# A change to a kernel

A Trainium2 kernel in Tile. Each change is traced through the code before it is run; then its result is given, and at the end why.

## The inputs

From the reference program:

~~~python
D_MODEL = 1024
BATCH = 1
SEQ = 512
DEPTH = 2
GRID_W = 64
CTX_LEN = 256
N_MIXERS = 3
Q_BLOCK = 128
ROPE_THETA = 10000.0
NORM_EPS = 1e-6
N_MOD = 6
MLA_HEADS = 8
MLA_Q_LORA = 512
MLA_KV_LORA = 256
MLA_NOPE = 128
MLA_ROPE = 64
MLA_V = 128
CONV_WIDTH = 3
CONV_DIM = D_MODEL
GQA_HEADS = 16
GQA_KV_HEADS = 8
GQA_HEAD_DIM = 128
MOE_GROUPS = 4
MOE_EXPERTS_PER_GROUP = 8
MOE_EXPERTS = MOE_GROUPS * MOE_EXPERTS_PER_GROUP
MOE_TOP_K = 2
MOE_FF = 512
MOE_BLOCK = 128
kernel_name = "hybrid_mla_conv_gqa_hier_moe_dit"
~~~

The reference program's inputs, by name, type and shape:

~~~text
x: float32 [1, 512, 1024]
c: float32 [1, 1024]
ctx: float32 [1, 256, 1024]
c_ctx: float32 [1024]
w_mod: float32 [2, 1024, 6144]
b_mod: float32 [2, 6144]
norm_mix_g: float32 [2, 1024]
norm_ffn_g: float32 [2, 1024]
mla_w_dq: float32 [1, 1024, 512]
mla_g_q: float32 [1, 512]
mla_w_uq: float32 [1, 512, 1536]
mla_w_dkv: float32 [1, 1024, 320]
mla_g_kv: float32 [1, 256]
mla_w_ukv: float32 [1, 256, 2048]
mla_w_o: float32 [1, 1024, 1024]
conv_w_in: float32 [1, 1024, 3072]
conv_w: float32 [1, 3, 1024]
conv_w_out: float32 [1, 1024, 1024]
gqa_w_qkv: float32 [0, 1024, 4096]
gqa_q_norm_g: float32 [0, 128]
gqa_k_norm_g: float32 [0, 128]
gqa_w_o: float32 [0, 2048, 1024]
moe_w_group: float32 [2, 1024, 4]
moe_b_group: float32 [2, 4]
moe_w_expert: float32 [2, 1024, 32]
moe_b_expert: float32 [2, 32]
moe_w_gate: float32 [2, 32, 1024, 512]
moe_w_up: float32 [2, 32, 1024, 512]
moe_w_down: float32 [2, 32, 512, 1024]
final_norm_g: float32 [1024]
~~~

## The kernel

This version passes the check below. Parts that the changes do not touch are left out, as marked.

~~~python
from contextlib import ExitStack
import numpy as np
import concourse.bass as bass
import concourse.tile as tile
from concourse import mybir
from concourse._compat import with_exitstack
F32 = mybir.dt.float32
F32R = mybir.dt.float32r
BF16 = mybir.dt.bfloat16
I32 = mybir.dt.int32
AF = mybir.ActivationFunctionType
ALU = mybir.AluOpType
AX = mybir.AxisListType.X
PSUM = bass.MemoryType.PSUM
P = 128
D = 1024
SEQ = 512
CTX = 256
NKEY = CTX + SEQ
DEPTH = 2
GRID_W = 64
HEADS = 8
ROPE = 64
NOPE = 128
QL = 512
KVL = 256
EXPERTS = 32
GROUPS = 4
PER = 8
FF = 512
SLOTS = 64
# ... lines 32 to 34 left out
NTAB = 5
C_ID = 0
# ... lines 37 to 49 left out
def _constants():
# ... lines 51 to 67 left out
    for r in range(P):
        a, lo, i = (r % ROPE) // 32, (r % 32) < half, r % half
# ... lines 70 to 74 left out
def backbone(ctx: ExitStack, tc: tile.TileContext, A, out):
    nc = tc.nc
    sync, act, dve, pool, pe = nc.sync, nc.scalar, nc.vector, nc.gpsimd, nc.tensor
    keep = ctx.enter_context(tc.tile_pool(name="keep", bufs=1))
# ... lines 79 to 87 left out
    def split(hi, lo, src, lo_engine=dve):
# ... lines 89 to 112 left out
    ident = kc[:, C_ID:C_ID + P]
    iota = kc[:, C_IOTA:C_IOTA + SEQ]
    i8 = kc[:, C_I8:C_I8 + PER]
    ones = keep.tile([P, P], F32, name="ones")
    dve.memset(ones, 1.0)
    ones_b = keep.tile([P, P], BF16, name="ones_b")
    dve.memset(ones_b, 1.0)
    tri_b = keep.tile([P, P], BF16, name="tri_b")
    bcol = keep.tile([P, DEPTH, 6, 8], F32, name="bcol")
    gcol = keep.tile([P, 2, DEPTH, 8], F32, name="gcol")
    mcol = keep.tile([P, DEPTH, 6, 2, 8], F32, name="mcol")
    R = keep.tile([P, 4, EXPERTS, NTAB], BF16, name="R")
    posm = keep.tile([P, 4, EXPERTS], F32, name="posm")
    novi = keep.tile([1, EXPERTS], I32, name="novi")
    def mod_load(l, g, j):
        wt = wblk(f"wm{l}{g}{j}")
# ... lines 129 to 136 left out
        tps = psum.tile([P, 4, P], F32, tag="s1", name=f"mtp{l}{g}")
# ... lines 138 to 151 left out
    def mod_steps(psum, l, g):
# ... lines 153 to 155 left out
        def step(js):
            mps = psum.tile([P, 512], F32, tag="s1", name=f"mps{l}{g}{js[0]}")
            for j in js:
                mod_product(mps, mv[j], j, j == js[0], j == js[-1])
            m = mps.rearrange("k (p q) -> k p q", q=4)
            if js[0] == 0:
# ... lines 162 to 164 left out
            if js[-1] == 7:
                mod_finish(psum, l, g)
        return load, step
    def diag_rows(diag, col):
        dve.tensor_mul(diag.rearrange("k (p j) -> k p j", j=8),
                       ident.unsqueeze(2).to_broadcast([P, P, 8]),
                       col.unsqueeze(1).to_broadcast([P, P, 8]))
    def rstd_of(sp, ss, n, dim, name):
        v = sp.tile([P, n], F32, tag=f"rv{n}", bufs=2, name=name + "v")
        dve.tensor_scalar(v, ss, 1.0 / dim, EPS, op0=ALU.mult, op1=ALU.add)
        s = sp.tile([P, n], F32, tag=f"rs{n}", bufs=2, name=name + "s")
        act.activation(s, v, AF.Sqrt)
        r = sp.tile([P, n], F32, tag=f"rr{n}", bufs=4, name=name + "r")
        dve.reciprocal(r, s)
# ... lines 179 to 181 left out
        dve.tensor_scalar(t, t, -0.5, 1.5, op0=ALU.mult, op1=ALU.add)
        dve.tensor_mul(r, r, t)
        return r
    def sq_sum(dst, src, width, junk):
        act.activation(junk[:, :width], src, AF.Square, accum_out=dst)
    def transposed(tp, src):
        v = src.rearrange("t (p j) -> t j p", j=8)
        for j in range(8):
            pe.transpose(tp[:, j, :], v[:, j, :], ident)
    gates = {(l, e, i): None for l in range(DEPTH) for e in range(EXPERTS) for i in range(4)}
    downs = {}
    def load_gates(l, n, blk):
        e, h, w = n // 4, n % 4 // 2, ("moe_w_gate", "moe_w_up")[n % 2]
        if e < EXPERTS:
            b = blk(f"gu{l}_{n}", F32).rearrange("p (j f) -> p j f", j=4)
            sync.dma_start(b, A[w][l, e].rearrange("(p j) f -> p j f", j=8)[:, 4 * h:4 * h + 4, :])
            gates[l, e, n % 4] = b
    def load_down(l, e):
        if e < EXPERTS:
            downs[l, e] = []
            for h in range(2):
                b = wblk(f"d{l}_{e}_{h}").rearrange("p (q f) -> p q f", q=2)
                sync.dma_start(b, A["moe_w_down"][l, e][256 * h:256 * h + 256].rearrange("(q p) f -> p q f", q=2))
                downs[l, e].append(b)
    def wo_half(w, nm, dh, rawblk, blk):
        wv = w.rearrange("(k p) f -> p k f", p=P)
        raws, hi, lo, steps = [], [], [], []
        def load():
            for kh in range(2):
                raw = rawblk(f"wo{nm}{dh}{kh}")
                sync.dma_start(raw.rearrange("p (k f) -> p k f", k=4),
                               wv[:, 4 * kh:4 * kh + 4, dh * 512:(dh + 1) * 512])
                raws.append(raw)
        def make(kh, k):
            if k == 0:
                hi.append(blk(f"woh{nm}{dh}{kh}", F32R))
                lo.append(blk(f"wol{nm}{dh}{kh}", F32R))
            s = slice(k * 512, (k + 1) * 512)
            split(hi[kh][:, s], lo[kh][:, s], raws[kh][:, s], pool if k % 2 else dve)
        for kh in range(2):
# ... lines 222 to 228 stand in the diff
        gps = psum.tile([P, D], F32, tag="s2", name=f"g1ps{l}")
        for h in range(2):
            pe.matmul(gps[:, h * 512:(h + 1) * 512], ones, diag[:, h * 512:(h + 1) * 512], start=True, stop=True)
        act.copy(g1, gps)
        opt = big(f"opt{l}").rearrange("p (b f) -> p b f", b=4)
        n = 0
        for dh in range(2):
            wh, wl = halves[dh]
            for t in range(4):
                ps = psum.tile([P, 512], F32, tag="s1", name=f"op{l}{dh}{t}")
                for k in range(8):
# ... lines 240 to 245 stand in the diff
                xs = x[t][:, dh * 512:(dh + 1) * 512]
# ... lines 247 to 265 stand in the diff
            xn = hold["xn"][:, t % 2]
            ss = sp.tile([P, 1], F32, tag="ss1", bufs=4, name=f"fs{l}{t}")
# ... lines 268 to 291 stand in the diff
            def new(*shape):
                n = int(np.prod(shape))
                v = tb[:, at[0]:at[0] + n]
                at[0] += n
                if len(shape) == 2:
                    v = v.rearrange("p (a b) -> p a b", b=shape[1])
# ... lines 298 to 395 stand in the diff
            tA, tB = ozblk(f"mA{l}", F32), ozblk(f"mB{l}", F32)
            xTs = [tA[:, i * 1024:(i + 1) * 1024].rearrange("p (j s) -> p j s", j=8) for i in range(2)]
            yst = mp.tile([P, 2, 512], F32R, name=f"yst{l}")
            ohs = mp.tile([P, 512], F32R, name=f"ohs{l}")
            sl, hT = tB[:, :256], tB[:, 256:512]
            g2 = tB[:, 512:1024]
            xTo = tB[:, 1024:1536].rearrange("p (j s) -> p j s", s=SLOTS)
            ys = tB[:, 1536:2048]
            tab = mp.tile([P, EXPERTS + 1, 2], F32, name=f"tab{l}")
            tabh = mp.tile([P, EXPERTS, 2], F32, name=f"tabh{l}")
            sel = mp.tile([P, 2], F32, name=f"sel{l}")
            NB = 2
            def wgt(name, dt):
                return ozblk(name, dt) if int(name.split("_")[1]) % 11 > 8 else big(name, dt)
            def onehot(pos, first, nb, tag):
                pt = mp.tile([P, 4, nb, SLOTS], BF16, tag=f"pt{nb}", bufs=nb, name=f"pt{l}_{tag}")
                dve.tensor_tensor(pt, pos.unsqueeze(3).to_broadcast([P, 4, nb, SLOTS]),
                                  iota[:, first:first + SLOTS].unsqueeze(1).unsqueeze(1).to_broadcast([P, 4, nb, SLOTS]),
                                  op=ALU.is_equal)
                return pt
            def table(pt, r, nb, c0, tag):
                tb = psum.tile([P, nb, NTAB], F32, tag="xt", name=f"tb{l}_{tag}")
                for i in range(nb):
                    for t in range(4):
                        for h in range(2):
                            pe.matmul(tb[64 * h:64 * h + 64, i, :], pt[:, t, i, :], r[:, t, i, :],
                                      start=t == 0, stop=t == 3, tile_position=(0, 64 * h))
                cc = slice(c0, c0 + nb)
# ... lines 424 to 431 stand in the diff
                            pe.matmul(xt[:, j - js[0], :], part(t, w)[:, j, :], pt[:, t].rearrange("p i s -> p (i s)"),
                                      start=j == js[0] and t == 0 and w == 0, stop=j == js[-1] and t == 3 and w == 2)
                def out_():
                    for j in js:
                        act.activation(dst[:, j, :], xt[:, j - js[0], :], AF.Identity,
                                       bias=mcol[:, l, 3, 0, j:j + 1], scale=mcol[:, l, 4, 0, j:j + 1])
                if not evac:
                    return out_
                out_()
            def gate_up(xT, e, n, gu, between):
                c = FF * n // P
                for j in range(8):
                    for s in range(2):
                        w = gates[l, e, j // 4 * 2 + s]
                        for h in range(P // n):
                            pe.matmul(gu[n * h:n * h + n, s, :], xT[:, j, :n], w[:, j % 4, c * h:c * h + c],
                                      start=j == 0 and s == 0, stop=j == 7 and s == 1, tile_position=(0, n * h))
                    if j in between:
                        between[j]()
                act.activation(sl[:, :c], gu[:, 0, :], AF.Silu)
                dve.tensor_mul(sl[:, :c], sl[:, :c], gu[:, 1, :])
            def h_T(n, tag):
                c = FF * n // P
                tp = psum.tile([P, 256], F32, tag="ht", name=f"htp{l}_{tag}")[:, :c]
                for q in range(c // P):
                    pe.transpose(tp[:, q * P:(q + 1) * P], sl[:, q * P:(q + 1) * P], ident)
                act.copy(hT[:, :c], tp)
            def down(e, n, y):
                d = downs[l, e]
                for i in range(2):
                    for k in ((i, i + 2) if n == SLOTS else (i,)):
                        for h in range(2):
                            for u in (range(1) if n == SLOTS else range(2)):
                                at = 64 * h + n * u
                                s = k % 2 * P + k // 2 * 64 if n == SLOTS else n * (2 * u + k)
                                r = k // 2 if n == SLOTS else u
                                pe.matmul(y[at:at + n, :], hT[:, s:s + n], d[r][:, k % 2, 512 * h:512 * h + 512],
                                          start=k == 0, stop=k == (3 if n == SLOTS else 1), tile_position=(0, at))
            def weighted(y, tw, eng):
                dve.scalar_tensor_tensor(ys, y, tw[:, 1:2], g2, op0=ALU.mult, op1=ALU.mult)
                y0, y1 = yst[:, 0], yst[:, 1]
                act.copy(y0[:64], ys[:64])
                act.copy(y1[64:], ys[64:])
                dve.tensor_scalar(ohs, iota, tw[:, 0:1], None, op0=ALU.is_equal)
                eng.tensor_sub(y0[64:], ys[:64], y0[:64].bitcast(F32))
                eng.tensor_sub(y1[:64], ys[64:], y1[64:].bitcast(F32))
            def combine(ns, tag):
                for n in ns:
                    t, h = n // 2, n % 2
                    cps = psum.tile([P, 512], F32, tag="c", bufs=3, name=f"c{l}_{tag}_{n}")
# ... lines 482 to 484 left out
            def block(e, pos, first, tag):
                pt = onehot(pos, first, 1, tag)
                xr = psum.tile([P, 512], F32, tag="xt", name=f"xr{l}_{tag}")
                for t in range(4):
                    for w in range(3):
                        for h in range(2):
                            pe.matmul(xr[64 * h:64 * h + 64, :], pt[:, t, 0, :], part(t, w)[:, 4 * h:4 * h + 4, :],
                                      start=t == 0 and w == 0, stop=t == 3 and w == 2, tile_position=(0, 64 * h))
                act.copy(ys, xr)
                table(pt, R[:, :, e:e + 1, :], 1, EXPERTS, tag)
# ... lines 495 to 497 left out
                for j in range(4):
                    for h in range(2):
                        k = 4 * h + j
                        act.activation(xTo[:, k, :], tx[:, j, h], AF.Identity,
                                       bias=mcol[:, l, 3, 0, k:k + 1], scale=mcol[:, l, 4, 0, k:k + 1])
                slo, hTo = ys[:, :256], ys[:, 256:]
                for q in range(2):
                    c = slice(q * P, (q + 1) * P)
                    gu = psum.tile([P, 2, P], F32, tag="o" if q == 0 else "c", bufs=1 if q == 0 else 3, name=f"gu{l}_{tag}{q}")
                    for j in range(8):
                        j = 4 * (j % 2) + j // 2
                        for s in range(2):
                            for h in range(2):
                                pe.matmul(gu[64 * h:64 * h + 64, s], xTo[:, j, :],
                                          gates[l, e, j // 4 * 2 + s][:, j % 4, 256 * h + q * P:256 * h + (q + 1) * P],
                                          start=j == 0 and s == 0, stop=j == 7 and s == 1, tile_position=(0, 64 * h))
                    act.activation(slo[:, c], gu[:, 0], AF.Silu)
                    dve.tensor_mul(slo[:, c], slo[:, c], gu[:, 1])
                y = psum.tile([P, 512], F32, tag="ht", name=f"y{l}_{tag}")
                dve.tensor_scalar(ohs, iota, tab[:, EXPERTS, 0:1], None, op0=ALU.is_equal)
                for q in range(2):
                    c = slice(q * P, (q + 1) * P)
                    tp = psum.tile([P, P], F32, tag="xt", name=f"htp{l}_{tag}{q}")
                    pe.transpose(tp, slo[:, c], ident)
                    act.copy(hTo[:, c], tp)
                    for k in (q, q + 2):
                        for h in range(2):
                            pe.matmul(y[64 * h:64 * h + 64, :], hTo[:, q * P + k // 2 * 64:q * P + k // 2 * 64 + 64],
                                      downs[l, e][k // 2][:, k % 2, 512 * h:512 * h + 512],
                                      start=k == 0, stop=k == 3, tile_position=(0, 64 * h))
                y0, y1 = yst[:, 0], yst[:, 1]
                cs = [slice(q * 256, (q + 1) * 256) for q in range(2)]
                for c in cs:
                    dve.scalar_tensor_tensor(ys[:, c], y[:, c], tab[:, EXPERTS, 1:2], g2[:, c], op0=ALU.mult, op1=ALU.mult)
                    act.copy(y0[:64, c], ys[:64, c])
                    act.copy(y1[64:, c], ys[64:, c])
                for c in cs:
                    dve.tensor_sub(y0[64:, c], ys[:64, c], y0[:64, c].bitcast(F32))
                    dve.tensor_sub(y1[:64, c], ys[64:, c], y1[64:, c].bitcast(F32))
                for q, c in enumerate(cs):
                    for t in range(4):
                        cps = psum.tile([P, 2, 256], F32, tag="c", bufs=3, name=f"c{l}_{tag}_{t}{q}")
# ... lines 540 to 543 left out
            def overflow(e, nv):
                with tc.If(nv > 1):
                    block(e, posm[:, :, e:e + 1], SLOTS, f"o{e}")
                    with tc.If(nv > 2):
                        block(e, posm[:, :, e:e + 1], 2 * SLOTS, f"p{e}")
                        with tc.If(nv > 3):
                            po = mp.tile([P, 4, 1], F32, tag="po", name=f"po{l}_{e}")
                            dve.tensor_scalar_add(po, posm[:, :, e:e + 1], -float(2 * SLOTS))
                            with tc.For_i(3, nv, 1):
                                dve.tensor_scalar_add(po, po, -float(SLOTS))
                                block(e, po, 0, f"q{e}")
            pts = {}
            def tables(b):
                es = slice(b * NB, (b + 1) * NB)
                pts[b] = onehot(posm[:, :, es], 0, NB, f"b{b}")
                def rest():
                    table(pts[b], R[:, :, es, :], NB, b * NB, f"b{b}")
                    for g in range(4):
                        dve.tensor_copy(tabh[32 * g:32 * g + 32, es], tab[64 * (g // 2):64 * (g // 2) + 32, es])
# ... lines 563 to 578 stand in the diff
                b, i = e // NB, e % NB
                more, j0 = b + 1 < EXPERTS // NB, 4 * i
                between, rest = {}, []
                if more:
                    between[1] = lambda: fetch(pts[b + 1], xTs[(b + 1) % 2], range(j0, j0 + 2), f"b{b + 1}n{n}")
                if e:
                    between[3] = lambda: combine(range(3), f"{e - 1}n{n}")
                    between[5] = lambda: combine(range(3, 6), f"{e - 1}n{n}")
                gu = psum.tile([P, 2, 256], F32, tag="gu", name=f"gu{l}_{e}_{n}")[:, :, :FF * n // P]
                gate_up(xTs[b % 2][:, :, SLOTS * i:SLOTS * i + SLOTS], e, n, gu, between)
                dve.tensor_copy(sel, (tab if n == SLOTS else tabh)[:, e])
                if more:
                    evac = fetch(pts[b + 1], xTs[(b + 1) % 2], range(j0 + 2, j0 + 4), f"b{b + 1}n{n}", False)
                h_T(n, f"{e}n{n}")
                if more:
                    evac()
# ... lines 595 to 597 left out
            for e in range(EXPERTS):
                b = e // NB
                nv = nc.values_load(novi[0:1, e:e + 1], min_val=0, max_val=SEQ // SLOTS)
                y = psum.tile([P, 512], F32, tag="y", name=f"y{l}_{e}")
                with tc.If(nv > 0) as many:
                    expert(e, SLOTS, y)
                    overflow(e, nv)
                with many.Else():
                    expert(e, SLOTS // 2, y)
                if e % 2 and b + 2 < EXPERTS // NB:
                    tables(b + 2)()
                weighted(y, sel, pool)
                if e == EXPERTS - 1:
                    combine(range(8), e)
                for n in range(4 * e + 11, 4 * e + 15):
                    load_gates(l, n, wgt)
                load_down(l, e + 3)
    QW = NOPE + ROPE
    KW = KVL + ROPE
    scale = float(QW ** -0.5)
    st_ps = ExitStack()
    psum_ = st_ps.enter_context(tc.tile_pool(name="ps0", bufs=1, space=PSUM))
    class _PS:
        def __init__(self, p, n2, n1):
            self.p, self.n = p, {"s2": n2, "s1": n1}
        def tile(self, shape, dt, tag, name):
            return self.p.tile(shape, dt, tag=tag, name=name, bufs=self.n[tag])
    ps0 = _PS(psum_, 2, 4)
# ... lines 626 to 629 left out
    with tc.tile_pool(name="start", bufs=1) as sp:
        x0 = load_x("xa")
        cx = sp.tile([P, 2, D], F32, name="cx")
        sync.dma_start(cx, A["ctx"][0].rearrange("(t p) d -> p t d", p=P))
# ... lines 634 to 636 left out
        for h in range(2):
            raw = wblk(f"wdq{h}")
            sync.dma_start(raw.rearrange("p (j f) -> p j f", j=4),
                           A["mla_w_dq"][0].rearrange("(p j) f -> p j f", j=8)[:, 4 * h:4 * h + 4, :])
            wdq.append(raw)
        sync.dma_start(ks, A["consts"][:, C_KEEP:C_START])
        sync.dma_start(kq, A["consts"][:, C_START:])
        gq = sp.tile([P, QL], F32, name="gq")
# ... lines 645 to 655 left out
        mps = ps0.tile([P, 512], F32, tag="s1", name="mps00")
        xsrc = x0 + [cx[:, 0], cx[:, 1]]
        xn = [sp.tile([P, D], F32, tag="xn", bufs=2, name=f"xn{i}") for i in range(6)]
        for g in ((0, 1), (2, 3), (4, 5)):
            ss = sp.tile([P, 2], F32, tag="ss2", bufs=2, name=f"xss{g[0]}")
# ... lines 661 to 663 left out
            for i in g:
                dve.tensor_scalar_mul(xn[i], xsrc[i], r[:, i % 2:i % 2 + 1])
                tp = ps0.tile([P, 8, P], F32, tag="s2", name=f"xtp{i}")
# ... lines 667 to 682 left out
        def modulated(hi, lo, raw, l, r, j, eng=dve):
            dve.tensor_scalar(raw, raw, mcol[:, l, 1, r, j:j + 1], mcol[:, l, 0, r, j:j + 1], op0=ALU.mult, op1=ALU.add)
            split(hi, lo, raw, eng)
        cq = [ps0.tile([P, 512], F32, tag="s1", name=f"cq{i}") for i in range(4)]
# ... lines 687 to 712 left out
        def cq_norms():
            ss = sp.tile([P, 4], F32, name="cqss")
# ... lines 715 to 720 left out
        def cq_T(t):
            tp = ps0.tile([P, 4, P], F32, tag="s1", name=f"cqtp{t}")
# ... lines 723 to 739 left out
        def ckv_norm(p, os):
            ss = sp.tile([P, 2], F32, tag="ss2", bufs=2, name=f"ckss{p}")
# ... lines 742 to 767 left out
        def ckv_T(t):
            tp = ps0.tile([P, 2, P], F32, tag="s1", name=f"cktp{t}")
# ... lines 770 to 774 left out
        for p in range(3):
            ps = ps0.tile([P, 2, 512], F32, tag="s2", name=f"ckv{p}")
# ... lines 777 to 794 left out
    with tc.tile_pool(name="att", bufs=1) as sp:
# ... lines 796 to 799 left out
        oT = [None] * 4
# ... lines 801 to 824 left out
        def q_nope(h):
            uH, uL, _ = parts[h // 2]
            ps = ps0.tile([P, SEQ], F32, tag="s1", name=f"q{h}")
# ... lines 828 to 831 left out
        def q_rope(hp):
            uH, uL, _ = parts[hp]
            ps = ps0.tile([P, SEQ], F32, tag="s1", name=f"qrp{hp}")
# ... lines 835 to 843 left out
            sw = ps0.tile([P, SEQ], F32, tag="s1", name=f"sw{hp}")
# ... lines 845 to 857 left out
        def values(hp, ts_):
# ... lines 859 to 862 left out
            for t in ts_:
                ps = ps0.tile([P, 2, P], F32, tag="s1", name=f"v{hp}_{t}")
# ... lines 865 to 874 left out
                kps = ps0.tile([P, 512], F32, tag="s1", name=f"k{h}{lo_}")[:, :hi_ - lo_]
# ... lines 876 to 880 left out
        prob, pT = {}, {}
# ... lines 882 to 907 left out
        def prob_T(u):
# ... lines 909 to 914 left out
            for k3 in range(2):
                tp = ps0.tile([P, 3, P], F32, tag="s1", name=f"ptp{u}{k3}")
# ... lines 917 to 924 left out
            av = ps0.tile([P, 256], F32, tag="s1", name=f"av{f}")
# ... lines 926 to 932 left out
        hold = {}
        def rope_a(hp):
            hold[hp] = q_rope(hp)
        def rope_b(hp):
            q_swap(hp, *hold[hp])
# ... lines 938 to 952 left out
        steps = {lg: mod_steps(ps0, *lg) for lg in ((0, 1), (0, 2), (1, 0), (1, 1), (1, 2))}
        before = []
        for u in range(32):
            now, todo = todo[:(2, 2, 1, 1, 2, 1, 1, 1)[u % 8]], todo[(2, 2, 1, 1, 2, 1, 1, 1)[u % 8]:]
            for lg in steps:
                js = [j for l, g, j in before if (l, g) == lg]
                if js:
                    side[u].append(lambda f=steps[lg][1], js=js: f(js))
# ... lines 961 to 971 left out
        for u in range(32 + 1):
# ... lines 973 to 984 left out
            for f in side[u]:
                f()
            if u == 28:
                wo[0] = wo_half(A["mla_w_o"][0], 0, 0, wblk, wblk)
                wo[0][0]()
            if u >= 30:
                for f in wo[0][1][(u - 30) * 3:(u - 29) * 3]:
                    f()
        split(*attend(15))
    st_kv.close()
    bigp = ctx.enter_context(tc.tile_pool(name="big", bufs=12))
    def big(name, dt=F32):
        return bigp.tile([P, TILE * 4 // mybir.dt.size(dt)], dt, tag="blk", name=name)
# ... lines 998 to 1005 stand in the diff
                    f()
                if t == 3:
# ... lines 1008 to 1031 stand in the diff
            cw = sp.tile([P, 3, 8], F32, name="cw")
            with nc.allow_non_contiguous_dma(reason="3 x 1024 taps"):
                act.dma_start(cw, A["conv_w"][0].rearrange("w (m p) -> p w m", p=P))
            win = A["conv_w_in"][0].rearrange("(p j) f -> p j f", j=8)
            raws = {}
            def load_in(mq):
                for s in (1, 2, 0):
                    for h in range(2):
                        raw = wblk(f"wi{mq}{s}{h}")
                        sync.dma_start(raw.rearrange("p (j f) -> p j f", j=4),
                                       win[:, 4 * h:4 * h + 4, s * D + mq * 512:s * D + (mq + 1) * 512])
                        raws[mq, s, h] = raw.rearrange("p (j m c) -> p j m c", j=4, m=4)
            load_in(0)
            aH = [big(f"a1H{i}", F32R).rearrange("p (j t) -> p j t", j=4) for i in range(2)]
            aL = [big(f"a1L{i}", F32R).rearrange("p (j t) -> p j t", j=4) for i in range(2)]
            xT1 = [big(f"x1T{i}").rearrange("p (j t) -> p j t", j=4) for i in range(2)]
            xnb = [big(f"x1n{i}").rearrange("p (b f) -> p b f", b=2) for i in range(2)]
            for i in range(4):
                xn = xnb[i // 2][:, i % 2]
                ss = sp.tile([P, 1], F32, tag="ss1", bufs=4, name=f"yss{i}")
                sq_sum(ss, x1[i], D, xn)
                r = rstd_of(sp, ss, 1, D, f"yr{i}")
                dve.tensor_scalar_mul(xn, x1[i], r)
                tp = ps1.tile([P, 8, P], F32, tag="s2", name=f"ytp{i}")
                transposed(tp, xn)
                for h in range(2):
                    act.copy(xT1[h][:, :, i * P:(i + 1) * P], tp[:, 4 * h:4 * h + 4, :])
            ws_parts = {}
            def split_in(mm, s):
                w = big(f"wis{mm}{s}", F32R).rearrange("p (w j c) -> p w j c", w=2, j=8)
# ... lines 1062 to 1071 left out
            zT = [None] * 4
            wo1 = None
            for mm in range(8):
                if mm % 2 == 0:
                    zT[mm // 2] = ozblk(f"zT{mm // 2}").rearrange("p (w h t) -> p w h t", w=2, h=2)
                cps = {}
                for s in (1, 2, 0):
                    w = ws_parts[mm, s]
                    ps = ps1.tile([P, SEQ], F32, tag="s1", name=f"bcu{mm}{s}")
                    for j in range(8):
                        mm3(ps, w[:, 0, j], w[:, 1, j], aH[j // 4][:, j % 4, :], aL[j // 4][:, j % 4, :], j == 0, j == 7)
                    cps[s] = ps
# ... lines 1084 to 1087 left out
                if mm == 6:
                    wo1 = wo_half(A["conv_w_out"][0], 1, 0, wblk, wblk)
                    wo1[0]()
                if mm == 7:
                    for f in wo1[1]:
                        f()
                z = sp.tile([P, SEQ], F32, tag="z", name=f"z{mm}")
                act.copy(z, cps[1])
                cu = sp.tile([P, SEQ + 2], F32, tag="cu", name=f"cu{mm}")
                dve.memset(cu[:, 0:1], 0.0)
                dve.memset(cu[:, SEQ + 1:], 0.0)
                dve.tensor_mul(cu[:, 1:SEQ + 1], z, cps[2])
                dve.tensor_scalar_mul(z, cu[:, 0:SEQ], cw[:, 0, mm:mm + 1])
                dve.scalar_tensor_tensor(z, cu[:, 1:SEQ + 1], cw[:, 1, mm:mm + 1], z, op0=ALU.mult, op1=ALU.add)
                dve.scalar_tensor_tensor(z, cu[:, 2:SEQ + 2], cw[:, 2, mm:mm + 1], z, op0=ALU.mult, op1=ALU.add)
# ... lines 1103 to 1111 stand in the diff
        for t in range(4):
            if t % 2 == 0:
                ob = big(f"o{t}").rearrange("p (b f) -> p b f", b=2)
            o = ob[:, t % 2]
            ss = sp.tile([P, 1], F32, tag="ss1", bufs=4, name=f"oss{t}")
            sq_sum(ss, x1[t], D, o)
            r = rstd_of(sp, ss, 1, D, f"or{t}")
            dve.scalar_tensor_tensor(o, x1[t], r, fgr, op0=ALU.mult, op1=ALU.mult)
            sync.dma_start(out[0, t * P:(t + 1) * P, :], o)
_INS = ["x", "c", "ctx", "c_ctx", "w_mod", "b_mod", "norm_mix_g", "norm_ffn_g", "mla_w_dq", "mla_g_q", "mla_w_uq",
        "mla_w_dkv", "mla_g_kv", "mla_w_ukv", "mla_w_o", "conv_w_in", "conv_w", "conv_w_out", "moe_w_group",
        "moe_b_group", "moe_w_expert", "moe_b_expert", "moe_w_gate", "moe_w_up", "moe_w_down", "final_norm_g"]
_OUTS = [((1, SEQ, D), "float32")]
def kernel(**inputs):
# ... lines 1126 to 1129 left out
    for name in _INS:
        a = np.ascontiguousarray(inputs[name])
        arrays[f"in_{name}_dram"] = a
        args[name] = nc.dram_tensor(f"in_{name}_dram", a.shape, mybir.dt.from_np(a.dtype), kind="ExternalInput").ap()
    k = _constants()
    arrays["consts_dram"] = k
    args["consts"] = nc.dram_tensor("consts_dram", k.shape, F32, kind="ExternalInput").ap()
# ... lines 1137 to 1143 left out
~~~

## The check

Each version is built for the chip and then run in the instruction-level simulator with its race detector on. The run must end, and the outputs must be finite and agree with the reference within bounds. A version can fail by a data race, a semaphore race, a deadlock, NaN or inf, wrong values, a read of memory that it has not written, or a refusal by the build. The simulator fills memory that was never written with NaN and refuses most reads of bytes that still belong to an earlier tile. Tile gives a tile its slot at its first write; tiles of one tag take their slots in the order in which the code first writes them, while other ready work may be reordered; a deadlock over slots is found when the kernel is built. The race detector takes semaphore waits and drains, with what follows from them, as order. Queue order serves between TensorE's matmuls and transposes, except in the row-tile case below; on another engine it does not order a compute instruction's write after an earlier compute instruction's read, whatever the distance. It also counts as data races, when nothing orders them, two engines on one PSUM bank and 32-partition quadrant, reads included; two matmuls from different row tiles of one tiling mode into one bank and quadrant; and two Pool instructions in which different Q7 cores both read or both write the same 16 partitions, the cores being counted from each operand's start partition. A wait on an engine's compute instruction covers its earlier compute instructions. Most reads of SBUF or PSUM bytes last written under another tensor's name are refused, padding included.

## Change 1, to the kernel above

~~~diff
--- before.py
+++ after.py
@@ -222,7 +222,7 @@
             for k in range(4):
                 steps.append(lambda kh=kh, k=k: make(kh, k))
         return load, steps, hi, lo
-    def out_projection(psum, sp, l, hi, lo, halves, x, big, per_tile):
+    def out_projection(psum, sp, l, hi, lo, halves, x, big, within, per_tile):
         g1b = big(f"g1{l}")
         g1, diag = g1b[:, :D], g1b[:, D:]
         diag_rows(diag, mcol[:, l, 2, 0, :])
@@ -240,6 +240,8 @@
                     s = slice(k % 4 * 512, (k % 4 + 1) * 512)
                     mm3(ps, hi(k)[:, t * P:(t + 1) * P], lo(k)[:, t * P:(t + 1) * P],
                         wh[k // 4][:, s], wl[k // 4][:, s], k == 0, k == 7)
+                    if k == 6:
+                        within(dh, t)
                 tmp = opt[:, n % 4]
                 n += 1
                 dve.tensor_mul(tmp, ps, g1[:, dh * 512:(dh + 1) * 512])
@@ -247,19 +249,20 @@
                 dve.tensor_add(xs, xs, tmp)
                 per_tile(dh, t)
     def router_parts(psum, sp, l, x, big):
-        wr = sp.tile([P, 8, GROUPS + EXPERTS], F32, tag="wr", name=f"wr{l}")
+        NL = GROUPS + EXPERTS
+        wr = sp.tile([P, 8, NL], F32, tag="wr", name=f"wr{l}")
         act.dma_start(wr[:, :, :GROUPS], A["moe_w_group"][l].rearrange("(p j) f -> p j f", j=8))
         act.dma_start(wr[:, :, GROUPS:], A["moe_w_expert"][l].rearrange("(p j) f -> p j f", j=8))
-        bg = sp.tile([P, GROUPS], F32, tag="bg", name=f"bg{l}")
-        act.dma_start(bg, A["moe_b_group"][l].partition_broadcast(P))
-        be = sp.tile([P, EXPERTS], F32, tag="be", name=f"be{l}")
-        act.dma_start(be, A["moe_b_expert"][l].partition_broadcast(P))
-        lg = sp.tile([P, 4, GROUPS + EXPERTS], F32, tag="lg", name=f"lg{l}")
+        bias = sp.tile([P, NL], F32, tag="bge", name=f"bge{l}")
+        act.dma_start(bias[:, :GROUPS], A["moe_b_group"][l].partition_broadcast(P))
+        act.dma_start(bias[:, GROUPS:], A["moe_b_expert"][l].partition_broadcast(P))
+        lg = sp.tile([P, 4, NL], F32, tag="lg", name=f"lg{l}")
+        one_ = sp.tile([P, 1], F32, tag="one", name=f"one{l}")
         hold = {}
         fparts = [big(f"fp{l}{i}", BF16).rearrange("p (w f) -> p w f", w=4) for i in range(3)]
         def part(t, w):
             return (fparts[t][:, w] if t < 3 else fparts[w][:, 3]).rearrange("k (j p) -> k j p", j=8)
-        def one(t):
+        def norm(t):
             if t == 0:
                 hold["xn"] = big(f"xn{l}").rearrange("p (b f) -> p b f", b=2)
                 hold["fT"] = big(f"fT{l}").rearrange("p (b j t) -> p b j t", b=2, j=8)
@@ -268,24 +271,38 @@
             sq_sum(ss, x[t], D, xn)
             r = rstd_of(sp, ss, 1, D, f"fr{l}{t}")
             dve.tensor_scalar_mul(xn, x[t], r)
+            if t == 3:
+                act.activation(one_, ss, AF.Exp, scale=0.0)
         def parts_of(t):
             v = hold["xn"][:, t % 2].rearrange("k (p j) -> k j p", j=8)
+            eng = pool if t == 3 else dve
             for w in range(3):
-                act.copy(part(t, w), v)
+                if t == 3 and w == 0:
+                    act.copy(part(t, w), v)
+                else:
+                    eng.tensor_copy(part(t, w), v)
                 if w < 2:
-                    dve.tensor_sub(v, v, part(t, w))
-        def two(t):
+                    eng.tensor_sub(v, v, part(t, w))
+        def turn(t):
             xn, fT = hold["xn"][:, t % 2], hold["fT"][:, t % 2]
             tp = psum.tile([P, 8, P], F32, tag="s2", name=f"ftp{l}{t}")
             transposed(tp, xn)
             for j in range(8):
-                act.activation(fT[:, j], tp[:, j, :], AF.Identity,
-                               bias=mcol[:, l, 3, 0, j:j + 1], scale=mcol[:, l, 4, 0, j:j + 1])
-            ps = psum.tile([P, GROUPS + EXPERTS], F32, tag="s1", name=f"lgp{l}{t}")
+                m, b = mcol[:, l, 4, 0, j:j + 1], mcol[:, l, 3, 0, j:j + 1]
+                if j < 4:
+                    act.activation(fT[:, j], tp[:, j, :], AF.Identity, bias=b, scale=m)
+                else:
+                    dve.tensor_scalar(fT[:, j], tp[:, j, :], m, b, op0=ALU.mult, op1=ALU.add)
+        def logits(t):
+            fT = hold["fT"][:, t % 2]
+            ps = psum.tile([P, P], F32, tag="s1", name=f"lgp{l}{t}")
             for j in range(8):
-                pe.matmul(ps, fT[:, j, :], wr[:, j, :], start=j == 0, stop=j == 7)
-            act.copy(lg[:, t, :], ps)
-            parts_of(t)
+                pe.matmul(ps[:NL], wr[:, j, :], fT[:, j, :], start=j == 0, stop=j == 7)
+            lT = sp.tile([P, P], F32, tag="lT", name=f"lT{l}{t}")
+            act.copy(lT[:NL], ps[:NL])
+            pt = psum.tile([P, NL], F32, tag="s1", name=f"lgt{l}{t}")
+            pe.transpose(pt, lT[:NL], ident[:NL, :NL])
+            act.copy(lg[:, t, :], pt)
         def route():
             tb = big(f"rtmp{l}")
             at = [0]
@@ -298,98 +315,105 @@
                 elif len(shape) == 3:
                     v = v.rearrange("p (a b c) -> p a b c", b=shape[1], c=shape[2])
                 return v
-            def softmax(src, w):
-                m, e, s = new(4), new(4, w), new(4)
-                dve.tensor_reduce(m, src, axis=AX, op=ALU.max)
-                dve.tensor_sub(e, src, m.unsqueeze(2).to_broadcast([P, 4, w]))
-                act.activation(e, e, AF.Exp)
-                dve.tensor_reduce(s, e, axis=AX, op=ALU.add)
-                dve.reciprocal(s, s)
-                dve.tensor_mul(e, e, s.unsqueeze(2).to_broadcast([P, 4, w]))
-                return e
-            def first_max(v, w):
-                m, q, k, o = new(4), new(4, w), new(4), new(4, w)
-                dve.tensor_reduce(m, v, axis=AX, op=ALU.max)
-                dve.tensor_tensor(q, v, m.unsqueeze(2).to_broadcast([P, 4, w]), op=ALU.is_lt)
-                iw = i8[:, :w].unsqueeze(1).to_broadcast([P, 4, w])
-                dve.scalar_tensor_tensor(q, q, 100.0, iw, op0=ALU.mult, op1=ALU.add)
-                dve.tensor_reduce(k, q, axis=AX, op=ALU.min)
-                dve.tensor_tensor(o, iw, k.unsqueeze(2).to_broadcast([P, 4, w]), op=ALU.is_equal)
-                return o
-            def dot(a, b, w):
-                t, s = new(4, w), new(4)
-                dve.tensor_mul(t, a, b)
-                dve.tensor_reduce(s, t, axis=AX, op=ALU.add)
-                return s
-            gp = softmax(lg[:, :, :GROUPS], GROUPS)
-            gb = new(4, GROUPS)
-            dve.tensor_add(gb, gp, bg.unsqueeze(1).to_broadcast([P, 4, GROUPS]))
-            gh = first_max(gb, GROUPS)
-            gw = dot(gp, gh, GROUPS)
-            sel, eb = new(4, PER), new(4, PER)
-            big4 = new(4, PER, GROUPS)
-            ghb = gh.unsqueeze(2).to_broadcast([P, 4, PER, GROUPS])
-            dve.tensor_mul(big4, lg[:, :, GROUPS:].rearrange("p t (g e) -> p t e g", g=GROUPS), ghb)
-            dve.tensor_reduce(sel, big4, axis=AX, op=ALU.add)
-            big5 = new(4, PER, GROUPS)
-            dve.tensor_mul(big5, be.rearrange("p (g e) -> p e g", g=GROUPS).unsqueeze(1)
-                           .to_broadcast([P, 4, PER, GROUPS]), ghb)
-            dve.tensor_reduce(eb, big5, axis=AX, op=ALU.add)
-            ep = softmax(sel, PER)
-            dve.tensor_add(eb, eb, ep)
-            o1 = first_max(eb, PER)
-            dve.scalar_tensor_tensor(eb, o1, -1e30, eb, op0=ALU.mult, op1=ALU.add)
-            o2 = first_max(eb, PER)
-            oo = new(4, PER)
-            dve.tensor_add(oo, o1, o2)
-            asg, W = new(4, EXPERTS), new(4, EXPERTS)
+            def wide(v, w):
+                return v.unsqueeze(2).to_broadcast([P, v.shape[1], w])
+            def parts2(v):
+                return (v[:, :4 * GROUPS].rearrange("p (t g) -> p t g", g=GROUPS),
+                        v[:, 4 * GROUPS:].rearrange("p (t e) -> p t e", e=PER))
+            def tiled(v):
+                return v[:, :, :GROUPS], v[:, :, GROUPS:].rearrange("p t (g e) -> p t g e", g=GROUPS)
+            m = [new(4), new(4 * GROUPS)]
+            rs = new(4 + 4 * GROUPS)
+            rsum = [rs[:, :4], rs[:, 4:]]
+            prob, sc = new(4 * NL), new(4 * NL)
+            (gp, ep), (gs, es), lgs = parts2(prob), parts2(sc), tiled(lg)
+            gq, gh, gk = new(4, GROUPS), new(4, GROUPS), new(4)
+            q, o, k = new(4 * GROUPS, PER), [new(4 * GROUPS, PER), new(4 * GROUPS, PER)], m[1]
+            ie = i8.unsqueeze(1).to_broadcast([P, 4 * GROUPS, PER])
+            ig = i8[:, :GROUPS].unsqueeze(1).to_broadcast([P, 4, GROUPS])
+            def deep(v):
+                return v.rearrange("p (t g) e -> p t g e", g=GROUPS)
+            def each(f, *vs):
+                for i in range(2):
+                    f(i, (GROUPS, PER)[i], *[v[i] for v in vs])
+            dve.tensor_reduce(m[0], lgs[0], axis=AX, op=ALU.max)
+            dve.tensor_reduce(m[1].rearrange("p (t g) -> p t g", g=GROUPS), lgs[1], axis=AX, op=ALU.max)
+            dve.tensor_sub(gp, lgs[0], wide(m[0], GROUPS))
+            dve.tensor_sub(deep(ep), lgs[1], deep(wide(m[1], PER)))
+            act.activation(prob, prob, AF.Exp)
+            pr = (gp, ep)
+            each(lambda i, w, p: dve.tensor_reduce(rsum[i], p, axis=AX, op=ALU.add), pr)
+            dve.reciprocal(rs, rs)
+            each(lambda i, w, p: dve.tensor_mul(p, p, wide(rsum[i], w)), pr)
+            bt = bias.unsqueeze(1).to_broadcast([P, 4, NL])
+            dve.tensor_add(gs, gp, bt[:, :, :GROUPS])
+            dve.tensor_add(es.rearrange("p (t g) e -> p t (g e)", g=GROUPS), ep.rearrange("p (t g) e -> p t (g e)", g=GROUPS),
+                           bt[:, :, GROUPS:])
+            dve.tensor_reduce(m[0], gs, axis=AX, op=ALU.max)
+            dve.tensor_reduce(m[1], es, axis=AX, op=ALU.max)
+            dve.tensor_tensor(gq, gs, wide(m[0], GROUPS), op=ALU.is_lt)
+            dve.tensor_tensor(q, es, wide(m[1], PER), op=ALU.is_lt)
+            dve.scalar_tensor_tensor(gq, gq, 100.0, ig, op0=ALU.mult, op1=ALU.add)
+            dve.scalar_tensor_tensor(q, q, 100.0, ie, op0=ALU.mult, op1=ALU.add)
+            dve.tensor_reduce(gk, gq, axis=AX, op=ALU.min)
+            dve.tensor_reduce(k, q, axis=AX, op=ALU.min)
+            dve.tensor_tensor(gh, ig, wide(gk, GROUPS), op=ALU.is_equal)
+            dve.tensor_tensor(o[0], ie, wide(k, PER), op=ALU.is_equal)
+            dve.tensor_mul(gq, gp, gh)
+            dve.scalar_tensor_tensor(es, o[0], -1e30, es, op0=ALU.mult, op1=ALU.add)
+            dve.tensor_reduce(m[1], es, axis=AX, op=ALU.max)
+            dve.tensor_tensor(q, es, wide(m[1], PER), op=ALU.is_lt)
+            dve.scalar_tensor_tensor(q, q, 100.0, ie, op0=ALU.mult, op1=ALU.add)
+            dve.tensor_reduce(k, q, axis=AX, op=ALU.min)
+            dve.tensor_tensor(o[1], ie, wide(k, PER), op=ALU.is_equal)
+            dve.tensor_add(q, o[0], o[1])
+            asg = sp.tile([P, 4, EXPERTS], BF16, tag="asg", name=f"asg{l}")
             ghe = gh.unsqueeze(3).to_broadcast([P, 4, GROUPS, PER])
-            def spread(dst, src):
-                dve.tensor_mul(dst.rearrange("p t (g e) -> p t g e", g=GROUPS), ghe,
-                               src.unsqueeze(2).to_broadcast([P, 4, GROUPS, PER]))
-            spread(asg, oo)
-            asg_b = sp.tile([P, 4, EXPERTS], BF16, tag="asgb", name=f"asgb{l}")
-            dve.tensor_copy(asg_b, asg)
+            dve.tensor_mul(asg.rearrange("p t (g e) -> p t g e", g=GROUPS), deep(q), ghe)
             pp = psum.tile([P, 4, EXPERTS], F32, tag="s1", name=f"pp{l}")
             for t in range(4):
                 for u in range(t + 1):
-                    pe.matmul(pp[:, t, :], tri_b if u == t else ones_b, asg_b[:, u, :], start=u == 0, stop=u == t)
+                    pe.matmul(pp[:, t, :], tri_b if u == t else ones_b, asg[:, u, :], start=u == 0, stop=u == t)
             cp = psum.tile([1, EXPERTS], F32, tag="s1", name=f"cp{l}")
             for u in range(4):
-                pe.matmul(cp, ones_b[:, :1], asg_b[:, u, :], start=u == 0, stop=u == 3)
-            w1, w2 = dot(ep, o1, PER), dot(ep, o2, PER)
-            wsum = new(4)
-            dve.tensor_add(wsum, w1, w2)
-            dve.reciprocal(wsum, wsum)
-            wt, t2 = new(4, PER), new(4, PER)
-            for w, o, dst in ((w1, o1, wt), (w2, o2, t2)):
-                dve.tensor_mul(w, w, wsum)
-                dve.tensor_mul(w, w, gw)
-                dve.tensor_mul(dst, o, w.unsqueeze(2).to_broadcast([P, 4, PER]))
-            dve.tensor_add(wt, wt, t2)
-            spread(W, wt)
-            left = W
-            for q in range(3):
-                dve.tensor_copy(R[:, :, :, 2 + q], left)
-                if q < 2:
-                    nxt = new(4, EXPERTS)
-                    dve.tensor_sub(nxt, left, R[:, :, :, 2 + q])
-                    left = nxt
+                pe.matmul(cp, ones_b[:, :1], asg[:, u, :], start=u == 0, stop=u == 3)
+            dve.tensor_reduce(gk, gq, axis=AX, op=ALU.add)
+            w = [new(4, GROUPS), new(4, GROUPS)]
+            for i in range(2):
+                dve.tensor_mul(q, ep, o[i])
+                dve.tensor_reduce(w[i].rearrange("p t g -> p (t g)"), q, axis=AX, op=ALU.add)
             p1 = new(4, EXPERTS)
             dve.scalar_tensor_tensor(p1, pp, 1.0, asg, op0=ALU.add, op1=ALU.mult)
             dve.tensor_scalar_add(posm, p1, -1.0)
-            cmp = new(EXPERTS, PER)[:1]
             cs = new(EXPERTS)[:1]
-            dve.tensor_copy(cs, cp)
-            th = new(PER)[:1]
-            dve.tensor_scalar(th, i8[:1, :], float(SLOTS), 0.0, op0=ALU.mult, op1=ALU.add)
-            dve.tensor_scalar(th[:, :1], th[:, :1], 0.0, float(SLOTS // 2), op0=ALU.mult, op1=ALU.add)
-            dve.tensor_tensor(cmp, cs.unsqueeze(2).to_broadcast([1, EXPERTS, PER]),
-                              th.unsqueeze(1).to_broadcast([1, EXPERTS, PER]), op=ALU.is_gt)
-            dve.tensor_reduce(cs, cmp, axis=AX, op=ALU.add)
-            dve.tensor_copy(novi, cs)
-        return one, two, route, part
-    def moe(l, x, big, part):
+            act.copy(cs, cp)
+            def rest():
+                ws_ = new(4, GROUPS)
+                dve.tensor_add(ws_, w[0], w[1])
+                dve.reciprocal(ws_, ws_)
+                dve.tensor_mul(ws_, ws_, gh)
+                dve.tensor_mul(ws_, ws_, wide(gk, GROUPS))
+                for i in range(2):
+                    dve.tensor_mul(w[i], w[i], ws_)
+                    dve.tensor_mul(o[i], o[i], wide(w[i].rearrange("p t g -> p (t g)"), PER))
+                dve.tensor_add(q, o[0], o[1])
+                left = q.rearrange("p (t g) e -> p t (g e)", g=GROUPS)
+                for n in range(3):
+                    dve.tensor_copy(R[:, :, :, 2 + n], left)
+                    if n < 2:
+                        dve.tensor_sub(left, left, R[:, :, :, 2 + n])
+                cmp = new(EXPERTS, PER)[:1]
+                th = new(PER)[:1]
+                dve.tensor_scalar(th, i8[:1, :], float(SLOTS), 0.0, op0=ALU.mult, op1=ALU.add)
+                dve.tensor_scalar(th[:, :1], th[:, :1], 0.0, float(SLOTS // 2), op0=ALU.mult, op1=ALU.add)
+                dve.tensor_tensor(cmp, cs.unsqueeze(2).to_broadcast([1, EXPERTS, PER]),
+                                  th.unsqueeze(1).to_broadcast([1, EXPERTS, PER]), op=ALU.is_gt)
+                dve.tensor_reduce(cs, cmp, axis=AX, op=ALU.add)
+                dve.tensor_copy(novi, cs)
+                act.activation(cs, cs, AF.Silu)
+            return rest
+        return norm, parts_of, turn, logits, route, part
+    def moe(l, x, big, part, weights):
         with ExitStack() as st:
             psum = st.enter_context(tc.tile_pool(name=f"mps{l}", bufs=1, space=PSUM))
             mp = st.enter_context(tc.tile_pool(name=f"mp{l}", bufs=1))
@@ -424,8 +448,8 @@
                 dve.tensor_reduce(tab[:, cc, 0], tb[:, :, 0:2], axis=AX, op=ALU.add)
                 dve.tensor_scalar_add(tab[:, cc, 0], tab[:, cc, 0], 4096.0)
                 dve.tensor_reduce(tab[:, cc, 1], tb[:, :, 2:5], axis=AX, op=ALU.add)
-            def fetch(pt, dst, js, tag, evac=True):
-                xt = psum.tile([P, len(js), NB * SLOTS], F32, tag="xt", name=f"xt{l}_{tag}_{js[0]}")
+            def fetch(pt, dst, js, tag, evac=True, bank="xt"):
+                xt = psum.tile([P, len(js), NB * SLOTS], F32, tag=bank, name=f"xt{l}_{tag}_{js[0]}")
                 for j in js:
                     for t in range(4):
                         for w in range(3):
@@ -563,16 +587,19 @@
                 return rest
             rest = tables(0)
             for h in range(2):
-                fetch(pts[0], xTs[0], range(4 * h, 4 * h + 4), "b0")
+                fetch(pts[0], xTs[0], range(4 * h, 4 * h + 4), "b0", bank="xt" if h else "o")
+            weights()
             rest()
+            tables(1)()
             diag = big(f"g2d{l}")[:, :D]
             diag_rows(diag, mcol[:, l, 5, 0, :])
             gps = psum.tile([P, 512], F32, tag="c", bufs=3, name=f"g2ps{l}")
-            for h in range(2):
-                pe.matmul(gps[64 * h:64 * h + 64, :], ones[:, :64], diag[:, h * 512:(h + 1) * 512],
-                          start=True, stop=True, tile_position=(0, 64 * h))
-            act.copy(g2, gps)
-            tables(1)()
+            def start():
+                for h in range(2):
+                    pe.matmul(gps[64 * h:64 * h + 64, :], ones[:, :64], diag[:, h * 512:(h + 1) * 512],
+                              start=True, stop=True, tile_position=(0, 64 * h))
+                act.copy(g2, gps)
+            start()
             for n in (8, 9, 10):
                 load_gates(l, n, wgt)
             def expert(e, n, y):
@@ -998,8 +1025,14 @@
     def finish_mixer(psum, sp, l, hi, lo, w, first_half, x):
         load1, steps1, h1, l1 = wo_half(w, l, 1, wblk, big)
         load1()
-        one, two, route, part = router_parts(psum, sp, l, x, big)
+        norm, parts_of, turn, logits, route, part = router_parts(psum, sp, l, x, big)
         work = list(steps1)
+        def within(dh, t):
+            if dh == 1:
+                if t:
+                    turn(t - 1)
+                if t > 1:
+                    logits(t - 2)
         def per_tile(dh, t):
             if dh == 0:
                 for f in work[2 * t:2 * t + 2]:
@@ -1008,24 +1041,26 @@
                     load_down(l, 0)
                     load_down(l, 1)
             else:
-                one(t)
+                norm(t)
                 if t:
-                    two(t - 1)
-        out_projection(psum, sp, l, hi, lo, ((first_half[2], first_half[3]), (h1, l1)), x, big, per_tile)
+                    parts_of(t - 1)
+        out_projection(psum, sp, l, hi, lo, ((first_half[2], first_half[3]), (h1, l1)), x, big, within, per_tile)
         load_down(l, 2)
         for n in range(6):
             load_gates(l, n, big)
-        two(3)
+        turn(3)
+        logits(2)
+        logits(3)
+        parts_of(3)
         for n in range(6, 8):
             load_gates(l, n, big)
-        route()
-        return part
+        return part, route()
     x1 = load_x("xb")
     with tc.tile_pool(name="sm0", bufs=1) as sp:
-        part = finish_mixer(ps0, sp, 0, lambda k: oT[k // 2][:, 0, k % 2, :], lambda k: oT[k // 2][:, 1, k % 2, :],
+        part, rest = finish_mixer(ps0, sp, 0, lambda k: oT[k // 2][:, 0, k % 2, :], lambda k: oT[k // 2][:, 1, k % 2, :],
                      A["mla_w_o"][0], wo[0], x1)
     st_ps.close()
-    moe(0, x1, big, part)
+    moe(0, x1, big, part, rest)
     with tc.tile_pool(name="ps1", bufs=1, space=PSUM) as psum_:
         ps1 = _PS(psum_, 2, 4)
         with tc.tile_pool(name="sm1", bufs=1) as sp:
@@ -1103,9 +1138,9 @@
                 dve.tensor_mul(z, z, cps[0])
                 split(zT[mm // 2][:, 0, mm % 2, :], zT[mm // 2][:, 1, mm % 2, :], z)
         with tc.tile_pool(name="sm1b", bufs=1) as sp:
-            part = finish_mixer(ps1, sp, 1, lambda k: zT[k // 2][:, 0, k % 2, :], lambda k: zT[k // 2][:, 1, k % 2, :],
+            part, rest = finish_mixer(ps1, sp, 1, lambda k: zT[k // 2][:, 0, k % 2, :], lambda k: zT[k // 2][:, 1, k % 2, :],
                          A["conv_w_out"][0], wo1, x1)
-    moe(1, x1, big, part)
+    moe(1, x1, big, part, rest)
     with tc.tile_pool(name="fin", bufs=1) as sp:
         fgr = big("fgr")[:, :D]
         act.dma_start(fgr, A["final_norm_g"].partition_broadcast(P))
~~~

### Trace

1. Hunks in order.
 - `out_projection` gains `within(dh, t)`, called at `k == 6`, inside an open accumulation group of tag `s1`.
 - `router_parts`: `bg` and `be` merge into `bias` (tag `bge`). `one_` and `lT` are new. `one`/`two` become `norm`, `turn`, `logits` and `parts_of`. Part of the evacuation moves to `dve`, and the t=3 parts move to `pool`.
 - `logits` now forms a transposed [36,128] product and turns it back.
 - `route` is rewritten over all groups; its tail becomes `rest`, run inside `moe`.
 - `fetch` gets a `bank`; the first fetch uses tag `o`. `weights()` is called, and `tables(1)()` moves ahead of `diag`.
 - `finish_mixer` reorders calls and returns two values; both callers unpack them.

2. Order of the pieces for dh=1.
 - t=0: `norm(0)`.
 - t=1: at k=6 `turn(0)`, then `norm(1)`, `parts_of(0)`.
 - t=2: `turn(1)`, `logits(0)`, then `norm(2)`, `parts_of(1)`.
 - t=3: `turn(2)`, `logits(1)`, `norm(3)`, `parts_of(2)`.
 - Afterwards: `turn(3)`, `logits(2)`, `logits(3)`, `parts_of(3)`.
 
 `parts_of` destroys xn in place. Does any turn come after it? turn(0) precedes parts_of(0), and turn(3) precedes parts_of(3). `norm(2)` rewrites xn half 0 after parts_of(0). `turn(2)` rewrites fT half 0 after logits(0), and `turn(3)` rewrites half 1 after logits(1). Program order is right everywhere, and Tile makes the waits from it.

3. PSUM inside the open group. `ps` of the projection holds one `s1` bank; `tp` is `s2`, and `lgp` and `lgt` take other `s1` slots. Per the Trainium skill's PSUM page, `first_mm` clears bits only in the bank it writes, so k=7 still accumulates onto its sum.

 Can slots lock? There are four `s1` slots. At within(1,3) the live ones are ps_3, perhaps ps_2 (freed by a `dve.tensor_mul` that needs only finished matmuls), `lgp` and `lgt`. No accessor that frees `lgp` or `lgt` waits on k=7. `s2` has two slots and at most one or two live. No cycle.

4. `turn`: `act` reads tp for j<4, `dve` for j≥4. Each j is 512 bytes, so j=0..3 fill the tile's first bank and j=4..7 the second. The two engines read different banks. The DVE scalars `m, b` are [P,1] fp32 columns of one dtype, as required. The result is scale times plus bias, equal to the Identity form.

5. `logits`: lhsT `wr[:, j, :]` is [128,36] and rhs `fT[:, j, :]` is [128,128], so the output is [36,128], matching `ps[:NL]`. `lT[:NL]` is written in full over 36 partitions. The transpose has K=36, `ident[:NL, :NL]` is [36,36], and the output [128,36] matches `pt`, all F32. Start partitions are 0, so only row tile 0 is used. `lg[:, t, :]` is written for all four t before `route` reads it.

6. `parts_of(3)` on Pool: all operands are in SBUF and span 128 partitions from 0, so each core keeps its own 16. w=0's copy is on `act`, the subtraction on `pool`; the cross-engine wait follows from tile history. Pool never touches PSUM here.

7. `route` shapes. `prob` has 144 columns: `gp` [P,4,4] and `ep` [P,16,8] are disjoint and together fill it, so the `Exp` over `prob` reads only written bytes. `rs` is 20 columns, both halves reduced before `reciprocal`. `sc` is filled by the two adds. `k` is `m[1]`: does the alias hurt? The first max is consumed by `is_lt` before the min overwrites it, and the min is consumed by `is_equal` before the next max. `gk` is consumed by `gh` before the add reduction rewrites it.

 The arena: 20+20+144+144+16+16+4+128+256+32+128+32 = 940, then in `rest` 16+256+8, giving 1220. `opt` splits the same block as 4×512, so 2048 columns exist.

8. Values. The old code selected the group first and took a softmax over its eight logits; the new one takes it per group and masks by `gh`. For the chosen group the numbers agree, and `asg` is zero elsewhere. The weight is w_i/(w1+w2)·gw, with `gk` as the gw sum of `gq` = `gp`·`gh`. In unchosen groups w1+w2 is a sum of softmax probabilities, positive unless exponentials underflow; could 0 times inf give NaN? That needs logits some ninety apart, implausible here. `asg` holds 0 or 1, exact in BF16, so `p1` is unchanged.

9. The deferred `rest` runs after pool `sm0` closes and after the PSUM pool closes. Which tiles does it read? `w`, `gh`, `gk`, `o`, `q` and `cs` live in `rtmp` from the still open `bigp`; `i8`, `R` and `novi` are in `keep`. `lg`, `bias`, `asg`, `pp` and `cp` are all finished in `route`; `cs` was copied out there. `posm` is written in `route`, before `tables(0)` reads it. `R[..., 2:5]` is written by `weights()` before `rest()` runs `table`, and `novi` before `values_load`. The final `Silu` overwrites `cs` after `novi` took it; nothing reads it later.

10. `big` slots, 12. At mid-projection: g1, opt, four halves, xn, fT and three fparts make 11. After the projection six of those go and gates 0..5 come: 11 again. Gates 6 and 7 take the twelfth slot and one freed by xn or fT; then three fparts, eight gates and rtmp are 12. In `moe`, `g2d` needs rtmp's slot: is anything that frees rtmp placed behind `g2d`? No, `weights()` is traced before `diag_rows`. Gate 8 goes to `big` (8 % 11 is 8), after `g2d`; gates 9 and 10 go to `ozblk`. No deadlock.

11. `moe` banks. `fetch` with `bank="o"` makes [P,4,128] F32, 2 KiB, one bank; tag `o` already serves `block`. xt, o, ht, gu, y and three c are 8 banks among printed tags. Then xt goes to the h=1 fetch, tb0 and tb1 in turn, each evacuated without needing a later one. `pt2` has two slots for b=0 and 1. Lines 495 to 497 are left out, but the tag of `tx` is untouched.

12. Space: `lT` and `one_` add a little over half a KiB to `sm0`/`sm1b`, which are closed before the larger `mp` opens. `one_` is `Exp` of 0 times a finite `ss`, thus 1, never read.

13. Weighing: nothing found fails. The riskiest access is `rest` reading `rtmp` inside `moe`, after other pools closed; `tb = big(f"rtmp{l}")`, from a pool that stays open, with `weights()` ahead of `g2d`, closes it. Residual doubt lies in the views such as `"p (t g) e -> p t (g e)"` and unseen lines. The forecast is a pass.

Verdict before the run: it passes the check (chance of passing: 83 in 100).

### Result

The version passed the check.

## Why change 1 passed

A near version deadlocked:

~~~text
DeadlockException: Deadlock detected!
Tile g2d0_4080 (needed by I-4081, InstTensorTensor from kernel.py::169) is waiting for a slot of tag 'blk' of pool 'big' (bufs=12); all of that tag's slots are held by fp00_3347, fp01_3348, fp02_3349, gu0_0_3758, gu0_1_3760, gu0_2_3762, gu0_3_3764, gu0_4_3766, gu0_5_3768, gu0_6_3820, gu0_7_3822, gu0_8_4074.
If the tiles on a line above must be live at the same time, raise bufs= for their tag or give some of them another tag.
  line 1174, in kernel: with tile.TileContext(nc) as tc:
~~~

From that version to this one:

~~~diff
--- before.py
+++ after.py
@@ -592,6 +592,4 @@
             rest()
             tables(1)()
-            for n in (8, 9, 10):
-                load_gates(l, n, wgt)
             diag = big(f"g2d{l}")[:, :D]
             diag_rows(diag, mcol[:, l, 5, 0, :])
@@ -603,4 +601,6 @@
                 act.copy(g2, gps)
             start()
+            for n in (8, 9, 10):
+                load_gates(l, n, wgt)
             def expert(e, n, y):
                 b, i = e // NB, e % NB
~~~

The tightest place is tag `blk` of pool `big`, with 12 slots. On entry to `moe`, three `fp` tiles, gates 0 to 7 and `rtmp` fill all 12. `g2d` can only take the slot that `rtmp` frees, and the last readers of `rtmp` are in `weights()`, called before `diag = big(f"g2d{l}")[:, :D]`. `start()` then consumes `diag` in two matmuls, so that slot comes free again, and `load_gates(l, n, wgt)` for n = 8 follows `start()` and takes it. Gates 9 and 10 go to `ozblk`, because `wgt` tests `% 11 > 8`.

The near version loads gates 8, 9 and 10 before `diag`. `gu0_8` then takes `rtmp`'s slot, and the message lists exactly `fp00` to `fp02` and `gu0_0` to `gu0_8` as holders while `g2d0` waits. None can leave: the gates and parts are last read in the expert loop, which comes after `g2d` in the code and needs `g2`. The deciding rule is stated in the check, and the message fits it: a tile gets its slot at its first write, and tiles of one tag are first written in code order.

On a chip. No chip run of this version is shown, and a pass in the simulator leaves that open.

The trace in hindsight. Step 10 decided it: it counts 12 holders, has `g2d` wait for `rtmp`, and puts gate 8 behind `g2d`. The near message shows the same 12 slots with gate 8 in front. Its counts hold: 11 in mid-projection, 11 after gates 0 to 5, then 12; step 7's 940 and 1220 hold too. Step 8's "implausible here" about 0 times inf is a guess about logits, settled by the run for these inputs only. Step 11 rested on left-out lines for `tx`, and the room in `ozblk` for gates 9 and 10 is also unprinted; the pass settles both for the simulator.

To carry over. When loads or scratch tiles of a full slot tag are reordered, list the holders at each first write in code order, and check that a short-lived tile gets the freed slot before a long-lived one whose readers depend on it.
